# Mixed prefill-and-decode transformer block with pooling, recurrent and two attention mixers

A Trainium2 kernel in raw Bass, and a series of changes to it. Each change is traced through the code, then its result is given.

The kernel runs one transformer block over 512 prompt tokens and 8 decode sequences of 4 tokens, with explicit semaphores and an instruction stream per engine. Weights arrive in chunks of 2048 columns; the Scalar engine makes the rounded part `w_hi`, the Vector engine the remainder `w_lo`, and the Tensor engine multiplies both against activations split the same way into `act_hi` and `act_lo`. Each norm passes square tiles from the Scalar engine to a running sum on the Vector engine, a ones matmul in banks 0 and 1, and back through `rstd`, `normed`, `a_high` and `a_low`. The decode stage streams paged keys and values by DMA, copies scores out of PSUM, exponentiates, transposes and weighs them. Counts on semaphores such as `d_score`, `d_pt`, `d_av` and `d_y` order that stage, and `end_stage` is a barrier between stages.

## The inputs

The reference program's inputs, by name, type and shape:

~~~text
x_prompt: float32 [1, 512, 2048]
x_sample: float32 [8, 4, 2048]
cache_fox_kv: float32 [1, 160, 128, 2, 8, 64]
cache_fox_logf: float32 [1, 160, 128, 8]
cache_sb_kv: float32 [1, 160, 128, 2, 8, 64]
state_pool: float32 [1, 8, 15, 512]
state_conv: float32 [1, 8, 3, 512]
state_lru: float32 [1, 8, 512]
page_table: int32 [8, 16]
norm1_g: float32 [1, 2048]
w_in: float32 [1, 2048, 4616]
pool_w: float32 [1, 4, 128, 128]
pool_scale: float32 [1, 512]
conv_w: float32 [1, 4, 512]
conv_b: float32 [1, 512]
lru_wa: float32 [1, 8, 64, 64]
lru_ba: float32 [1, 512]
lru_wx: float32 [1, 8, 64, 64]
lru_bx: float32 [1, 512]
lru_lambda: float32 [1, 512]
fox_bf: float32 [1, 8]
fox_q_g: float32 [1, 64]
fox_k_g: float32 [1, 64]
out_g: float32 [1, 2048]
w_out: float32 [1, 2048, 2048]
norm2_g: float32 [1, 2048]
w_up: float32 [1, 2048, 8192]
w_down: float32 [1, 8192, 2048]
~~~

## The kernel

This version passes the check below. Parts that the changes do not touch are left out, as marked.

~~~python
from contextlib import ExitStack
import numpy as np
import concourse.bass as bass
from concourse import mybir
F32 = mybir.dt.float32
F32R = mybir.dt.float32r
I32 = mybir.dt.int32
ALU = mybir.AluOpType
ACT = mybir.ActivationFunctionType
AX_X = mybir.AxisListType.X
P = 128
D_MODEL, D_GROUP, D_FF = 2048, 512, 8192
SEQ, DEC_BATCH, DEC_SEQ = 512, 8, 4
NEW = DEC_BATCH * DEC_SEQ
TOK = SEQ + NEW
HALF = TOK // 2
PAGE, PAST = 128, 2048
PAGES = PAST // PAGE
POOL_PAGES = 160
HEADS, HEAD_DIM = 8, 64
PAIRS = HEADS // 2
KEYS = PAST + NEW
KT = D_MODEL // P
GT = D_GROUP // P
ROWS = 32
POOL_MAX, CONV_W = 16, 4
LRU_C = 8.0
EPS = 1e-6
MASKED = -1.0e30
CHUNK = 2048
IN_GROUPS, OUT_GROUPS, FF_CHUNKS = 9, 4, 16
C_IN = 1
C_OUT = C_IN + 4 * IN_GROUPS
C_MLP = C_OUT + 4 * OUT_GROUPS
CHUNKS = C_MLP + 8 * FF_CHUNKS
U_POOL, X_LRU, G_LRU, FQ, FK, FV, SQ, SK, SV = range(9)
Y_POOL, Y_LRU, Y_SB, Y_FOX = U_POOL, X_LRU, G_LRU, FQ
_W = [("norm1", 16), ("norm2", 16), ("out_g", 16), ("pool_scale", 4), ("conv_w", 16), ("conv_b", 4),
# ... lines 39 to 43 left out
N_PARAM = _at
_K = [("ident", P), ("ones", P), ("same_head", P), ("fox_mask", P), ("sb_mask", P),
# ... lines 46 to 50 left out
N_CONST = _at
def build_step(nc, xT, weights, params, consts, neg_head, neg_seq, pool_w, lru_w, state_pool,
# ... lines 53 to 55 left out
    BASE = 16512
    A_CONST = BASE
    A_RAW = A_CONST + 8192
    A_PROJ = A_RAW + 6 * CHUNK * 4
    SLOT = GT * TOK * 4
    A_ACT = A_PROJ + IN_GROUPS * SLOT
    A_END = 229344
    A_KEEP = A_END - 29824
    def at(name, shape, dt, offset):
        return nc.alloc_sbuf_tensor_at(name, shape, dt, offset=offset)
    class Region:
        def __init__(self, start, end):
            self.next, self.end = start, end
        def take(self, name, shape, dt=F32):
            size = int(np.prod(shape[1:])) * 4
            t = at(name, shape, dt, self.next)
            self.next += (size + 31) // 32 * 32
            assert self.next <= self.end, (name, self.next, self.end)
            return t
# ... lines 75 to 128 left out
    stat = r.take("stat", [P, 3, 4])
    c_prompt = r.take("c_prompt", [HEADS, SEQ])
    r = Region(A_PROJ + G_LRU * SLOT, A_PROJ + (G_LRU + 1) * SLOT)
    sq_tmp = [r.take(f"sq_tmp{i}", [P, TOK]) for i in range(2)]
    rs_tmp = [r.take(f"rs_tmp{i}", [P, TOK]) for i in range(2)]
    r = Region(A_PROJ + 4 * SLOT, A_KEEP)
    k_ring = r.take("k_ring", [P, 2, 4, PAIRS, PAGE])
    v_ring = r.take("v_ring", [P, PAGES, D_GROUP])
    s_fox = r.take("s_fox", [P, KEYS])
    s_z = r.take("s_z", [P, KEYS])
    s_l = r.take("s_l", [P, KEYS])
    s_r = r.take("s_r", [P, KEYS])
    p_t = r.take("p_t", [P, 2, 4, P])
    o_sb = r.take("o_sb", [P, P])
    q_now = [r.take(f"q_now{x}", [P, PAIRS, ROWS]) for x in range(2)]
    neg_now = r.take("neg_now", [DEC_BATCH * HEADS, P])
    dstat = r.take("dstat", [P, 4])
    hid_hi = at("hid_hi", [P, 2, GT, TOK], F32R, A_PROJ)
    hid_lo = at("hid_lo", [P, 2, GT, TOK], F32R, A_PROJ + 2 * SLOT)
    x_res = at("x_res", [P, KT, TOK], F32, A_PROJ + 4 * SLOT)
    r = Region(A_PROJ + 8 * SLOT, A_ACT)
    n2_tmp = [r.take(f"n2_tmp{i}", [P, TOK]) for i in range(4)]
    bank = ctx.enter_context(nc.psum_tensor("bank", [P, 8, 512], F32))
    def pair_of(n):
        q = n % 4
        return bank[:, 2 * q:2 * q + 2, 0:HALF]
    def cc(name, a=0, n=1):
        return const[:, CONST[name] + a:CONST[name] + a + n]
    ident, ones, same_head = cc("ident", 0, P), cc("ones", 0, P), cc("same_head", 0, P)
    def pcol(name, k=0):
        return par[:, PARAM[name] + k:PARAM[name] + k + 1]
    D_NBA, D_NBX, D_SPL, D_FQ = 0, 4, 8, 12
    D_LE = 16
    def sem(name):
        return ctx.enter_context(nc.semaphore(name))
# ... lines 164 to 221 left out
    s_diff = sem("s_diff")
    f_pt, s_pt = sem("f_pt"), sem("s_pt")
    f_ptsb, s_ptsb = sem("f_ptsb"), sem("s_ptsb")
    f_av, s_av = sem("f_av"), sem("s_av")
    f_y, s_y = sem("f_y"), sem("s_y")
    q_staged, s_staged = sem("q_staged"), sem("s_staged")
    k_loaded = [sem(f"k_loaded{i}") for i in range(2)]
    v_loaded = [sem(f"v_loaded{i}") for i in range(4)]
    ld_ready = sem("ld_ready")
    d_rinv = sem("d_rinv")
    d_sp = sem("d_sp")
    d_sum = sem("d_sum")
    d_score = sem("d_score")
    d_copied = sem("d_copied")
    d_max = sem("d_max")
# ... lines 237 to 240 left out
    d_pt = sem("d_pt")
    d_ptsb = sem("d_ptsb")
    d_av = sem("d_av")
    d_o = sem("d_o")
    d_ot = sem("d_ot")
    d_y = sem("d_y")
    xr_in = sem("xr_in")
    sq_in = sem("sq_in")
    hid_h = sem("hid_h")
    hid_l = sem("hid_l")
    n_outs = [0]
    class Own:
        def __init__(self, eng, s):
            self.eng, self.s, self.n = eng, s, 0
        def then(self, ins):
            ins.then_inc(self.s, 1)
            self.n += 1
            return self.n
        def wait(self, n=None):
            self.eng.wait_ge(self.s, self.n if n is None else n)
    ENGINES = 5
    def end_stage(eng, n):
        eng.sem_inc(stage_end, 1)
        eng.wait_ge(stage_end, ENGINES * n)
    def load_chunk(sp, c0, i=0, step=0):
        if not (c0 < 2 and step == 0):
            sp.wait_ge(w_low, c0 - 1 + step * i)
        sp.dma_start(w_raw[c0 % 2][:], weights[bass.ds(c0 + step * i, 1)].rearrange("a p n -> (a p) n")
                     ).then_inc(w_loaded[c0 % 2], 16)
    def high_part(act, c0, i=0, step=0):
        act.wait_ge(w_loaded[c0 % 2], 16 * (c0 // 2 + 1) + 8 * step * i)
        if not (c0 < 2 and step == 0):
            act.wait_ge(strips, 4 * (c0 - 1) + 4 * step * i)
        nc.scalar.activation(w_hi[c0 % 2][:], w_raw[c0 % 2][:], ACT.Copy).then_inc(w_high, 1)
    def low_part(dve, c0, i=0, step=0):
        dve.wait_ge(w_high, c0 + 1 + step * i)
        nc.vector.tensor_tensor(w_lo[c0 % 2][:], w_raw[c0 % 2][:], w_hi[c0 % 2][:].bitcast(F32),
                                ALU.subtract).then_inc(w_low, 1)
    def multiply(pe, c0, rhs_hi, rhs_lo, first, last, i=0, step=0, tile0=None, split=None):
        if split:
            pe.wait_ge(a_low, split)
        pe.wait_ge(w_low, c0 + 1 + step * i)
        hi = w_hi[c0 % 2][:].rearrange("p (k n) -> p k n", k=4)
        lo = w_lo[c0 % 2][:].rearrange("p (k n) -> p k n", k=4)
        for m in range(4):
            n, per = tile0
            n += m
            out = pair_of(n)
            if first:
                pe.wait_ge(evac_a, n + 1 + per * i)
                pe.wait_ge(evac_b, n + 1 + per * i)
            for k in range(4):
                cols = slice(m * P, m * P + P)
                begin, end = first and k == 0, last and k == 3
                for h in range(2):
                    t = slice(h * HALF, h * HALF + HALF)
                    nc.tensor.matmul(out[:, h], hi[:, k, cols], rhs_hi[:, k, t], start=begin, stop=False)
                for h in range(2):
                    t = slice(h * HALF, h * HALF + HALF)
                    nc.tensor.matmul(out[:, h], hi[:, k, cols], rhs_lo[:, k, t], start=False, stop=False)
                for h in range(2):
                    t = slice(h * HALF, h * HALF + HALF)
                    ins = nc.tensor.matmul(out[:, h], lo[:, k, cols], rhs_hi[:, k, t], start=False, stop=end)
            ins.then_inc(strips, 1)
    def square_tiles(act, src, t0, tiles, tmp, k0, ready):
        for t in tiles:
            k = k0 + t
            ready(act, t)
            if t >= t0 + 2:
                act.wait_ge(summed, k - 1)
            elif t0 > 0:
                act.wait_ge(a_low, k - 1)
            nc.scalar.activation(tmp[t % 2][:], src(t), ACT.Square).then_inc(squares, 1)
    def norm_act(act, own, src, jobs, tmp, k0, j0, ready, between=None, squared=False):
        for j, (t0, n) in enumerate(jobs):
            if not squared:
# ... lines 317 to 326 left out
            own.wait()
            nc.scalar.activation(rs, rs, ACT.Exp, scale=-0.5).then_inc(rstd, 1)
            for t in range(t0, t0 + n):
                act.wait_ge(normed, k0 + t + 1)
                nc.scalar.activation(act_hi[:, t], tmp[t % 2][:], ACT.Copy).then_inc(a_high, 1)
    def sum_tiles(dve, t0, tiles, tmp, k0):
        for t in tiles:
            dve.wait_ge(squares, k0 + t + 1)
            if t == t0:
                nc.vector.tensor_copy(tmp[2][:], tmp[t % 2][:]).then_inc(summed, 1)
            else:
                dve.wait_ge(summed, k0 + t)
                nc.vector.tensor_tensor(tmp[2][:], tmp[2][:], tmp[t % 2][:], ALU.add).then_inc(summed, 1)
    def norm_dve(dve, src, gain, jobs, tmp, k0, j0, between=None, summed_up=False):
        for j, (t0, n) in enumerate(jobs):
            if not summed_up:
                if j > 0:
                    dve.wait_ge(sums_out, j0 + j)
                sum_tiles(dve, t0, range(t0, t0 + n), tmp, k0)
            if between:
                between()
            dve.wait_ge(rstd, j0 + j + 1)
            dve.wait_ge(summed, k0 + t0 + n)
            def low(t):
                dve.wait_ge(a_high, k0 + t + 1)
                nc.vector.tensor_tensor(act_lo[:, t], tmp[t % 2][:], act_hi[:, t].bitcast(F32),
                                        ALU.subtract).then_inc(a_low, 1)
            for t in range(t0, t0 + n):
                if t >= t0 + 2:
                    dve.wait_ge(a_low, k0 + t - 1)
                nc.vector.scalar_tensor_tensor(out=tmp[t % 2][:], in0=src(t), scalar=gain(t), in1=tmp[3][:],
                                               op0=ALU.mult, op1=ALU.mult).then_inc(normed, 1)
                if t > t0:
                    low(t - 1)
            low(t0 + n - 1)
            dve.wait_ge(a_low, k0 + t0 + n)
    def norm_pe(pe, jobs, tmp, k0, j0):
        for j, (t0, n) in enumerate(jobs):
            pe.wait_ge(summed, k0 + t0 + n)
            if j0 + j > 0:
                pe.wait_ge(rstd, j0 + j)
            for h in range(2):
                ins = nc.tensor.matmul(bank[:, h, 0:HALF], ones, tmp[2][:, h * HALF:h * HALF + HALF],
                                       start=True, stop=True)
            ins.then_inc(sums_out, 1)
    NORM1 = [(0, KT)]
    NORMY = [(GT * g, GT) for g in range(4)]
    NORM2 = [(0, KT)]
    y_slot = [Y_POOL, Y_LRU, Y_FOX, Y_SB]
    def y_src(t):
        return proj[:, y_slot[t // GT], t % GT]
    T_OUT = 1 + 4 * IN_GROUPS
    T_MLP = T_OUT + 4 * OUT_GROUPS
    T_LAST = T_MLP + 20 * FF_CHUNKS - 16
    UNITS = 4 * HEADS
    block = ctx.enter_context(nc.Block())
    @block.sync
    def _(sp):
# ... lines 385 to 423 left out
        for b in range(DEC_BATCH):
            sp.dma_start(log_decay[HEADS * b:HEADS * b + HEADS, PAST + DEC_SEQ * b:PAST + DEC_SEQ * b + DEC_SEQ],
                         logit[:, SEQ + DEC_SEQ * b:SEQ + DEC_SEQ * b + DEC_SEQ]).then_inc(table_in, 16)
        sp.wait_ge(outs, 16 * n_outs[0])
        sp.wait_ge(table_in, 16 * 8)
        end_stage(sp, 3)
        sp.dma_start(ids[:], page_ids).then_inc(table_in, 16)
        sp.wait_ge(table_in, 16 * 9)
        def load_keys(b, x, cache, first):
            for blk in range(4):
                for j in range(4):
                    page = sp.value_load(ids[0:1, bass.ds(PAGES * b + 4 * blk + j, 1)], min_val=0, max_val=POOL_PAGES - 1)
                    if j == 0 and not (first and blk < 2):
                        sp.wait_ge(d_score, 10 * b + 5 * x + (blk - 1 if blk >= 2 else blk - 2))
                    sp.dma_start(k_ring[:, blk % 2, j].rearrange("p h k -> p (h k)"),
                                 cache[bass.ds(page, 1)].rearrange("a p n -> (a p) n")).then_inc(k_loaded[blk % 2], 16)
        load_keys(0, 0, fox_k, True)
        load_keys(0, 1, sb_k, False)
        with sp.Fori(1, DEC_BATCH) as b:
            load_keys(b, 0, fox_k, False)
            load_keys(b, 1, sb_k, False)
        end_stage(sp, 4)
        for q in range(4):
            sp.dma_start(x_res[:, 4 * q:4 * q + 4], xT[:, 4 * q:4 * q + 4]).then_inc(xr_in, 16)
        with sp.Fori(0, (CHUNKS - C_OUT - 2) // 2) as i:
            load_chunk(sp, C_OUT + 2, i, 2)
            load_chunk(sp, C_OUT + 3, i, 2)
        if (CHUNKS - C_OUT) % 2:
            load_chunk(sp, CHUNKS - 1)
        for q in range(4):
            sp.wait_ge(evac_b, 4 + T_LAST + 4 * (q + 1))
            sp.dma_start(y_out[:, 4 * q:4 * q + 4], x_res[:, 4 * q:4 * q + 4]).then_inc(outs, 16)
            n_outs[0] += 1
        sp.wait_ge(outs, 16 * n_outs[0])
    @block.gpsimd
    def _(pool):
        own = Own(pool, pool_own)
        pool.wait_ge(consts_in, 32)
        end_stage(pool, 1)
        PRE = POOL_MAX - 1
        own.then(nc.gpsimd.memset(psum_a[:, 0:POOL_MAX], 0.0))
        own.then(nc.gpsimd.memset(psum_b[:, 0:POOL_MAX], 0.0))
        pool.wait_ge(small_in, 16 * 5)
        nc.gpsimd.tensor_copy(ext_pool[:, :, :, PRE:],
                              proj[:, U_POOL, :, SEQ:].rearrange("p g (b t) -> p g b t", b=DEC_BATCH)
                              ).then_inc(ext_ready, 1)
        for g in range(GT):
            w = 2 ** (g + 1)
            u = proj[:, U_POOL, g]
            if g >= 2:
                pool.wait_ge(gate_mm, 8 + g - 1)
            d = pool_d[g % 2]
            own.wait()
            own.then(nc.gpsimd.tensor_copy(psum_a[:, POOL_MAX:], u[:, 0:SEQ]))
            own.wait()
            pool.wait_ge(ext_ready, 2)
            own.then(nc.gpsimd.tensor_copy(pseq_a[:], ext_pool[:, g]))
            a, b, sa, sb_ = psum_a, psum_b, pseq_a, pseq_b
# ... lines 482 to 497 left out
            own.wait()
            nc.gpsimd.tensor_tensor(d[:], d[:], u, ALU.subtract).then_inc(pool_diff, 1)
        pool.wait_ge(pool_diff, GT)
        end_stage(pool, 2)
        own.then(nc.gpsimd.memset(log_decay[:, PAST:], 0.0))
# ... lines 503 to 505 left out
        pool.sem_inc(q_cleared, 1)
        pool.dma_start(idx[:], page_rows).then_inc(lf_gather, 16)
        pool.wait_ge(lf_gather, 16)
        own.then(nc.gpsimd.tensor_scalar(idx[:], idx[:], float(HEADS), par[0:DEC_BATCH * HEADS, PARAM["head_row"]:PARAM["head_row"] + 1],
                                         ALU.mult, ALU.add))
        own.wait()
        for j in range(PAGES):
            nc.gpsimd.indirect_dma_start(log_decay[:, PAGE * j:PAGE * j + PAGE], None, logf_cache,
                                         bass.IndirectOffsetOnAxis(ap=idx[:, j:j + 1], axis=0)).then_inc(lf_gather, 16)
        pool.wait_ge(lf_gather, 16 * (PAGES + 1))
        pool.sem_inc(lf_rows, 1)
        end_stage(pool, 3)
        def load_values(b, x, cache, first):
            for blk in range(4):
                for j in range(4):
                    page = pool.value_load(ids[0:1, bass.ds(PAGES * b + 4 * blk + j, 1)], min_val=0, max_val=POOL_PAGES - 1)
                    if j == 0 and not first:
                        pool.wait_ge(d_av, 10 * b + 5 * x + blk - 4)
                    pool.dma_start(v_ring[:, 4 * blk + j], cache[bass.ds(page, 1)].rearrange("a p n -> (a p) n")
                                 ).then_inc(v_loaded[blk], 16)
        def stage(b, first):
            if not first:
                pool.wait_ge(d_score, 10 * b - 5)
            nc.gpsimd.tensor_copy(q_now[0][:], q_pad[0][:, bass.ds(b, 1)].rearrange("p a h r -> p (a h) r")
                                  ).then_inc(q_staged, 1)
            nc.gpsimd.tensor_copy(neg_now[:], neg_seq_sb[:, bass.ds(b * P, P)]).then_inc(q_staged, 1)
            if not first:
                load_values(b - 1, 1, sb_v, False)
                pool.wait_ge(d_score, 10 * b)
            nc.gpsimd.tensor_copy(q_now[1][:], q_pad[1][:, bass.ds(b, 1)].rearrange("p a h r -> p (a h) r")
                                  ).then_inc(s_staged, 1)
            load_values(b, 0, fox_v, first)
        pool.wait_ge(table_in, 16 * 9)
        stage(0, True)
        with pool.Fori(1, DEC_BATCH) as b:
            stage(b, False)
        load_values(DEC_BATCH - 1, 1, sb_v, False)
        end_stage(pool, 4)
    @block.scalar
    def _(act):
        own = Own(act, act_own)
        def f(out, in_, func, **kw):
            return nc.scalar.activation(out, in_, func, **kw)
        act.sem_inc(evac_a, 4)
        act.wait_ge(consts_in, 32)
        def first_parts():
            high_part(act, 0)
            high_part(act, 1)
        norm_act(act, own, lambda t: x_in[:, t], NORM1, n1_tmp, 0, 0,
                 lambda e, t: e.wait_ge(x_loaded[t // 4], 16), first_parts)
        act.wait_ge(strips, 4)
        f(logit[:, 0:HALF], bank[0:HEADS, 0, 0:HALF], ACT.Copy).then_inc(evac_a, 1)
        high_part(act, 2)
        with act.Fori(0, IN_GROUPS) as g:
            for j in range(4):
# ... lines 561 to 565 left out
                high_part(act, C_IN + j + 2, g, 4)
        act.wait_ge(evac_a, 4 + T_OUT)
        act.wait_ge(w_high, C_OUT + 2)
        end_stage(act, 1)
        e1 = derived[:, 16:20]
# ... lines 571 to 594 left out
        for g in range(GT):
            act.wait_ge(gate_mm, 8 + g + 1)
            f(proj[:, Y_POOL, g].rearrange("p (h t) -> p h t", h=2), pair_of(g), ACT.Copy,
              scale=pcol("pool_scale", g)).then_inc(gate_read, 1)
        act.wait_ge(gate_read, 12)
        end_stage(act, 2)
        lf_e = rs_tmp[0][0:HEADS]
        own.then(f(lf_e, logit[:], ACT.Abs, bias=par[0:HEADS, PARAM["fox_b"]:PARAM["fox_b"] + 1]))
        own.wait()
        own.then(f(lf_e, lf_e, ACT.Exp, scale=-1.0))
        own.wait()
        f(lf_e, lf_e, ACT.Ln, bias=1.0).then_inc(lf_ln, 1)
        act.wait_ge(new_lf, 1)
        def v_store(n):
            act.wait_ge(v_turned, n + 1)
            x, tt = divmod(n, 5)
            if tt < 4:
                f(v_tok[x][:, tt], bank[:, 4 + n % 4], ACT.Copy).then_inc(v_stored, 1)
            else:
                f(v_new[x][:], bank[0:NEW, 4 + n % 4], ACT.Copy).then_inc(v_stored, 1)
        for t in range(8):
            src = proj[:, (FQ, FK)[t // 4], t % 4]
# ... lines 617 to 623 left out
            rs = rs_tmp[t % 2][:].rearrange("p (h t) -> p h t", h=2)
            own.then(f(rs, bank[:, 2 * (t % 2):2 * (t % 2) + 2, 0:HALF], ACT.Ln, scale=1.0 / HEAD_DIM, bias=EPS))
            own.wait()
            f(rs, rs, ACT.Exp, scale=-0.5).then_inc(head_rs, 1)
        v_store(8)
        v_store(9)
        nc.scalar.preload_act_table_set("natural_log_exp_and_others")
        for i in range(UNITS + 4):
            if i < UNITS:
                n = (i % 4 + 1) * P
                act.wait_ge(f_max, i + 1)
                if i >= 3:
                    act.wait_ge(f_pt, i - 2)
# ... lines 637 to 660 left out
                  ).then_inc(s_y, 1)
        act.wait_ge(s_y, UNITS)
        end_stage(act, 3)
        def fox_exp(b):
            act.wait_ge(d_max, b + 1)
            f(s_fox[:], s_fox[:], ACT.Exp, bias=dstat[:, 0:1], accum_out=dstat[:, 1:2]).then_inc(d_exp, 1)
        def sb_logs(b, base, per):
            act.wait_ge(d_copied, 10 * b + 10)
            s = act_own
            f(s_l[:], s_z[:], ACT.Abs).then_inc(s, 1)
            act.wait_ge(s, base + 1 + per)
            f(s_l[:], s_l[:], ACT.Exp, scale=-1.0).then_inc(s, 1)
            act.wait_ge(s, base + 2 + per)
            f(s_l[:], s_l[:], ACT.Ln, bias=1.0).then_inc(d_ln, 1)
        def sb_weights(b):
            act.wait_ge(d_diff, b + 1)
            f(s_z[:], s_z[:], ACT.Exp).then_inc(d_wgt, 1)
        def turn_store(b, x, first=False):
            for g in range(5):
                G = 10 * b + 5 * x + g
                act.wait_ge(d_pt, G + 1)
                if g >= 2:
                    act.wait_ge(d_av, G - 1)
                elif not first:
                    act.wait_ge(d_av, G - 2 * g)
                if g < 4:
                    f(p_t[:, g % 2], bank[:, 5 + g % 2].rearrange("p (j r) -> p j r", j=4), ACT.Copy).then_inc(d_ptsb, 1)
                else:
                    f(p_t[0:NEW, 0, 0], bank[0:NEW, 5, 0:P], ACT.Copy).then_inc(d_ptsb, 1)
        base = own.n
        fox_exp(0)
        sb_logs(0, base, 0)
        turn_store(0, 0, True)
        sb_weights(0)
        with act.Fori(1, DEC_BATCH) as b:
            fox_exp(b)
            turn_store(b - 1, 1)
            sb_logs(b, base, 2 * b)
            turn_store(b, 0)
            sb_weights(b)
        turn_store(DEC_BATCH - 1, 1)
        own.n = base + 2 * DEC_BATCH
        act.wait_ge(d_ptsb, 10 * DEC_BATCH)
        end_stage(act, 4)
        norm_act(act, own, y_src, NORMY, n2_tmp, KT, 1, lambda e, t: None)
        for g in range(OUT_GROUPS):
            for j in range(4):
                high_part(act, C_OUT + 4 * g + j + 2)
            square_tiles(act, lambda t: x_res[:, t], 0, range(4 * g, 4 * g + 4), n2_tmp, 2 * KT,
                         lambda e, t: e.wait_ge(evac_b, 4 + T_OUT + t + 1))
        norm_act(act, own, lambda t: x_res[:, t], NORM2, n2_tmp, 2 * KT, 5, None, squared=True)
        def up(c0, t0, h0_, slot, i=0, step=0):
            per = 20 * step // 8
            hp = step // 2
            for j in range(4):
                if j == 3:
                    def relu(m):
                        act.wait_ge(strips, 4 * (c0 + 3) + m + 1 + 4 * step * i)
                        if not (h0_ + m < 2 and step == 0):
                            act.wait_ge(sq_in, h0_ + m - 1 + hp * i)
                        r2 = n2_tmp[m % 2][:].rearrange("p (h t) -> p h t", h=2)
                        out = pair_of(t0 + m)
                        f(r2[:, 0], out[:, 0], ACT.Relu).then_inc(evac_a, 1)
                        f(r2[:, 1], out[:, 1], ACT.Relu).then_inc(evac_b, 1)
                    def high(m):
                        act.wait_ge(sq_in, h0_ + m + 1 + hp * i)
                        f(hid_hi[:, slot, m], n2_tmp[2 + m % 2][:], ACT.Copy).then_inc(hid_h, 1)
                    relu(0)
                    for m in range(1, 4):
                        relu(m)
                        high(m - 1)
                    high(3)
                if not (c0 + j + 2 >= CHUNKS and step == 0):
                    high_part(act, c0 + j + 2, i, step)
        def down(c0, i=0, step=0):
            for j in range(4):
                if not (c0 + j + 2 >= CHUNKS and step == 0):
                    high_part(act, c0 + j + 2, i, step)
# ... lines 739 to 748 left out
    def _(dve):
# ... lines 750 to 753 left out
        def first_parts():
            low_part(dve, 0)
            low_part(dve, 1)
# ... lines 757 to 760 left out
        with dve.Fori(0, IN_GROUPS) as g:
            for j in range(4):
# ... lines 763 to 767 left out
                low_part(dve, C_IN + j + 2, g, 4)
        dve.wait_ge(evac_b, 4 + T_OUT)
        dve.wait_ge(w_low, C_OUT + 2)
        end_stage(dve, 1)
        PRE = CONV_W - 1
# ... lines 773 to 789 left out
            def tap(k):
                return par[:, PARAM["conv_w"] + 4 * k + g:PARAM["conv_w"] + 4 * k + g + 1]
# ... lines 792 to 827 left out
        def by_seq(t):
            return t[:, :, SEQ:].rearrange("p g (b t) -> p g b t", b=DEC_BATCH)
# ... lines 830 to 835 left out
        def row(t):
            return t[:].rearrange("p g b t -> p (g b t)")
# ... lines 838 to 858 left out
        dve.wait_ge(lf_ln, 1)
        v.tensor_tensor(logit[:], sq_tmp[1][0:HEADS], rs_tmp[0][0:HEADS], ALU.subtract).then_inc(new_lf, 1)
        dve.wait_ge(new_lf, 1)
        v.tensor_tensor_scan(c_prompt[:], ones[0:HEADS, 0:1].to_broadcast([HEADS, SEQ]), logit[:, 0:SEQ], 0.0,
# ... lines 863 to 879 left out
        for i in range(UNITS + 4):
            if i < UNITS:
                n = (i % 4 + 1) * P
                dve.wait_ge(f_score, i + 1)
                v.tensor_reduce(stat[:, i % 3, 0:1], bank[:, i % 2, 0:n], AX_X, ALU.max, negate=True).then_inc(f_max, 1)
            if 2 <= i < UNITS + 2:
                k = i - 2
# ... lines 887 to 891 left out
            if 1 <= i <= UNITS:
# ... lines 893 to 905 left out
                own.wait()
                v.tensor_tensor(a, z, c, ALU.subtract).then_inc(s_diff, 1)
            if 3 <= i < UNITS + 3:
                k = i - 3
# ... lines 910 to 923 left out
        v.tensor_tensor_scan(log_decay[:], ones[0:n_rows, 0:1].to_broadcast([n_rows, KEYS]), log_decay[:], 0.0,
                             ALU.mult, ALU.add).then_inc(ld_ready, 1)
        def copy_scores(b, x, first=False):
            dst = (s_fox, s_z)[x]
            if not first:
                dve.wait_ge(d_pt, 10 * b + 5 * x - 5)
            for blk in range(5):
                dve.wait_ge(d_score, 10 * b + 5 * x + blk + 1)
                n = 512 if blk < 4 else NEW
                v.tensor_copy(dst[:, 512 * blk:512 * blk + n], bank[:, blk, 0:n]).then_inc(d_copied, 1)
            dve.wait_ge(d_copied, 10 * b + 5 * x + 5)
        def fox_max(b):
            v.tensor_reduce(dstat[:, 0:1], s_fox[:], AX_X, ALU.max, negate=True).then_inc(d_max, 1)
        def sb_sums(b):
            dve.wait_ge(d_ln, b + 1)
            v.scalar_tensor_tensor(out=s_l[:], in0=s_z[:], scalar=0.0, in1=s_l[:], op0=ALU.max, op1=ALU.add
                                   ).then_inc(d_sp, 1)
            dve.wait_ge(d_sp, b + 1)
            v.tensor_tensor_scan(s_r[:, ::-1], ones[:, 0:1].to_broadcast([P, KEYS]), s_l[:, ::-1], 0.0,
                                 ALU.mult, ALU.add).then_inc(d_sum, 1)
            dve.wait_ge(d_sum, b + 1)
            v.tensor_tensor(s_z[:], s_z[:], s_r[:], ALU.subtract).then_inc(d_diff, 1)
        def out_rows(b, x, first=False):
            u = 2 * b + x
            if x == 0:
                dve.wait_ge(d_exp, b + 1)
                v.reciprocal(dstat[:, 2:3], dstat[:, 1:2]).then_inc(d_rinv, 1)
                dve.wait_ge(d_rinv, b + 1)
            dve.wait_ge(d_av, 5 * u + 5)
            if not first:
                dve.wait_ge(d_ot, u)
            if x == 0:
                v.tensor_scalar(o_sb[:], bank[:, 7, 0:P], dstat[:, 2:3], None, ALU.mult).then_inc(d_o, 1)
            else:
                v.tensor_copy(o_sb[:], bank[:, 7, 0:P]).then_inc(d_o, 1)
        def out_features(b, x):
            dve.wait_ge(d_ot, 2 * b + x + 1)
            turned = bank[:, 7, P:2 * P].rearrange("p (a r) -> p a r", a=PAIRS)
            for h in range(2):
                o = HEAD_DIM * h
                v.tensor_copy(proj[o:o + HEAD_DIM, (Y_FOX, Y_SB)[x], :, bass.ds(SEQ + DEC_SEQ * b, DEC_SEQ)],
                              turned[o:o + HEAD_DIM, :, DEC_SEQ * h:DEC_SEQ * h + DEC_SEQ]).then_inc(d_y, 1)
# ... lines 966 to 970 left out
        with dve.Fori(1, DEC_BATCH) as b:
            copy_scores(b, 0)
            fox_max(b)
            out_features(b - 1, 0)
            out_rows(b - 1, 1)
            copy_scores(b, 1)
            sb_sums(b)
            out_features(b - 1, 1)
            out_rows(b, 0)
        out_features(DEC_BATCH - 1, 0)
        out_rows(DEC_BATCH - 1, 1)
        out_features(DEC_BATCH - 1, 1)
        dve.wait_ge(d_y, 4 * DEC_BATCH)
        end_stage(dve, 4)
        norm_dve(dve, y_src, lambda t: pcol("out_g", t), NORMY, n2_tmp, KT, 1)
        def add_to_x(c0, t0, first_tile, i=0, step=0):
            for m in range(4):
                n = t0 + m
                x = x_res[:, first_tile + m]
                dve.wait_ge(strips, 4 * c0 + m + 1 + 4 * step * i)
                dve.wait_ge(evac_b, n + 1 + step * 40 // 16 * i)
                for h, free in enumerate((evac_a, evac_b)):
                    t = slice(h * HALF, h * HALF + HALF)
                    v.tensor_tensor(x[:, t], x[:, t], pair_of(n)[:, h], ALU.add).then_inc(free, 1)
        dve.wait_ge(xr_in, 64)
        for g in range(OUT_GROUPS):
            c = C_OUT + 4 * g
            for j in range(4):
                if j == 3:
                    add_to_x(c + 3, T_OUT + 4 * g, 4 * g)
                low_part(dve, c + j + 2)
            sum_tiles(dve, 0, range(4 * g, 4 * g + 4), n2_tmp, 2 * KT)
        norm_dve(dve, lambda t: x_res[:, t], lambda t: pcol("norm2", t), NORM2, n2_tmp, 2 * KT, 5, summed_up=True)
        def up(c0, t0, h0_, slot, i=0, step=0):
            hp, per = step // 2, step * 40 // 16
            for j in range(4):
                if j == 3:
                    def square(m):
                        dve.wait_ge(evac_b, 4 + t0 + m + 1 + per * i)
                        if not (h0_ + m < 2 and step == 0):
                            dve.wait_ge(hid_l, h0_ + m - 1 + hp * i)
                        v.tensor_tensor(n2_tmp[2 + m % 2][:], n2_tmp[m % 2][:], n2_tmp[m % 2][:], ALU.mult
                                        ).then_inc(sq_in, 1)
                    def low(m):
                        dve.wait_ge(hid_h, h0_ + m + 1 + hp * i)
                        v.tensor_tensor(hid_lo[:, slot, m], n2_tmp[2 + m % 2][:], hid_hi[:, slot, m].bitcast(F32),
                                        ALU.subtract).then_inc(hid_l, 1)
                    square(0)
                    for m in range(1, 4):
                        square(m)
                        low(m - 1)
                    low(3)
                if not (c0 + j + 2 >= CHUNKS and step == 0):
                    low_part(dve, c0 + j + 2, i, step)
        def down(c0, t0, i=0, step=0):
            for j in range(4):
                add_to_x(c0 + j, t0 + 4 * j, 4 * j, i, step)
                if not (c0 + j + 2 >= CHUNKS and step == 0):
                    low_part(dve, c0 + j + 2, i, step)
# ... lines 1030 to 1037 left out
        down(CHUNKS - 4, T_LAST)
    @block.tensor
    def _(pe):
        mm = nc.tensor.matmul
        pe.wait_ge(consts_in, 32)
        norm_pe(pe, NORM1, n1_tmp, 0, 0)
        pe.wait_ge(w_low, 1)
        hi = w_hi[0][:].rearrange("p (k n) -> p k n", k=KT)
        lo = w_lo[0][:].rearrange("p (k n) -> p k n", k=KT)
        for k in range(KT):
            pe.wait_ge(a_low, k + 1)
            for w, a in ((hi, act_hi), (hi, act_lo), (lo, act_hi)):
                for h in range(2):
                    last = k == KT - 1 and w is lo
                    ins = mm(bank[:, h, 0:HALF], w[:, k], a[:, k, h * HALF:h * HALF + HALF],
                             start=(k == 0 and w is hi and a is act_hi), stop=last)
            if k % 4 == 3:
                ins.then_inc(strips, 1)
        with pe.Fori(0, IN_GROUPS) as g:
            for j in range(4):
                multiply(pe, C_IN + j, act_hi[:, 4 * j:4 * j + 4], act_lo[:, 4 * j:4 * j + 4], j == 0, j == 3,
                         g, 4, (1, 4))
        pe.wait_ge(strips, 4 * C_OUT)
        end_stage(pe, 1)
        pe.wait_ge(small_in, 16 * 5)
# ... lines 1063 to 1077 left out
        def turn_values(n):
            x, tt = divmod(n, 5)
            if n >= 4:
                pe.wait_ge(v_stored, n - 3)
            rows = P if tt < 4 else NEW
            for ft in range(GT):
                ins = nc.tensor.transpose(bank[0:rows, 4 + n % 4, P * ft:P * ft + P],
                                          proj[:, (FV, SV)[x], ft, P * tt:P * tt + rows], ident)
            ins.then_inc(v_turned, 1)
# ... lines 1087 to 1112 left out
        def turn(k, x):
            src, n = (pf[k % 3], ps[k % 2])[x], k % 4 + 1
            for j in range(n):
                ins = nc.tensor.transpose(bank[:, 4 + x, P * j:P * j + P], src[:, P * j:P * j + P], ident)
            ins.then_inc((f_pt, s_pt)[x], 1)
        def weigh(k, x):
            h, q = divmod(k, 4)
            o = HEAD_DIM * (h % 2)
            src = (ptf, pts)[x][k % 2]
            for j in range(q + 1):
                ins = mm(bank[o:o + HEAD_DIM, 6 + x, 0:P], v_tok[x][:, j, HEAD_DIM * h:HEAD_DIM * h + HEAD_DIM],
                         src[:, P * j:P * j + P], start=(j == 0), stop=(j == q))
            ins.then_inc((f_av, s_av)[x], 1)
# ... lines 1126 to 1157 left out
        def seq_scores(b, x, first=False):
            u = 2 * b + x
            if x == 0:
                pe.wait_ge(q_staged, 2 * b + 2)
            else:
                pe.wait_ge(s_staged, b + 1)
            for blk in range(5):
                n = 512 if blk < 4 else NEW
                if blk < 4:
                    pe.wait_ge(k_loaded[blk % 2], 128 * u + 64 * (blk // 2 + 1))
                if not first:
                    pe.wait_ge(d_copied, 5 * u + blk - 4)
                s = bank[:, blk, 0:n]
                if x == 0:
                    mm(s, neg_now[:], log_decay[:, 512 * blk:512 * blk + n], start=True, stop=False)
                for a in range(PAIRS):
                    rhs = k_ring[:, blk % 2, :, a] if blk < 4 else k_new[x][:, a]
                    ins = mm(bank[ROWS * a:ROWS * a + ROWS, blk, 0:n], q_now[x][:, a], rhs, start=(x == 1),
                             stop=(blk < 4))
                if blk == 4:
                    masks = cc(("fox_new", "sb_new")[x], 0, DEC_BATCH * NEW)
                    ins = mm(s, ident, masks[:, bass.ds(NEW * b, NEW)], start=False, stop=True)
                ins.then_inc(d_score, 1)
        def seq_turn(b, x, g, first):
            G = 10 * b + 5 * x + g
# ... lines 1183 to 1192 left out
                ins = nc.tensor.transpose(bank[0:NEW, 5, 0:P], src[:, PAST:KEYS], ident)
            ins.then_inc(d_pt, 1)
        def seq_weigh(b, x, g, first):
            u = 2 * b + x
            if g < 4:
                pe.wait_ge(d_ptsb, 5 * u + g + (1 if g < 3 else 2))
                pe.wait_ge(v_loaded[g], 64 * (u + 1))
            if g == 0 and not first:
                pe.wait_ge(d_y, 2 * u)
            for j in range(4 if g < 4 else 1):
                for a in range(PAIRS):
                    rows, cols = slice(ROWS * a, ROWS * a + ROWS), slice(P * a, P * a + P)
                    if g < 4:
                        w, vals = p_t[:, g % 2, j, rows], v_ring[:, 4 * g + j, cols]
                    else:
                        w, vals = p_t[0:NEW, 0, 0, rows], v_new[x][:, cols]
                    ins = mm(bank[rows, 7, 0:P], w, vals, start=(g == 0 and j == 0), stop=(g == 4))
            ins.then_inc(d_av, 1)
        def seq_output(b, x, first=False):
            pe.wait_ge(*((d_exp, b + 1) if x == 0 else (d_wgt, b + 1)))
            seq_turn(b, x, 0, first)
            for g in range(1, 5):
                seq_turn(b, x, g, first)
                seq_weigh(b, x, g - 1, first)
            seq_weigh(b, x, 4, first)
        def turn_output(b, x):
            pe.wait_ge(d_o, 2 * b + x + 1)
            nc.tensor.transpose(bank[:, 7, P:2 * P], o_sb[:], ident).then_inc(d_ot, 1)
# ... lines 1221 to 1231 left out
        turn_output(DEC_BATCH - 1, 0)
        seq_output(DEC_BATCH - 1, 1)
        turn_output(DEC_BATCH - 1, 1)
        pe.wait_ge(d_ot, 2 * DEC_BATCH)
        end_stage(pe, 4)
        norm_pe(pe, NORMY, n2_tmp, KT, 1)
        pe.wait_ge(rstd, 5)
        for g in range(OUT_GROUPS):
            for j in range(4):
                multiply(pe, C_OUT + 4 * g + j, act_hi[:, 4 * j:4 * j + 4], act_lo[:, 4 * j:4 * j + 4], j == 0, j == 3,
                         tile0=(T_OUT + 4 * g, 0), split=KT + 4 * (j + 1))
        norm_pe(pe, NORM2, n2_tmp, 2 * KT, 5)
        pe.wait_ge(rstd, 6)
        def up(c0, t0, i=0, step=0):
            for j in range(4):
                multiply(pe, c0 + j, act_hi[:, 4 * j:4 * j + 4], act_lo[:, 4 * j:4 * j + 4], j == 0, j == 3,
                         i, step, (t0, step * 40 // 16), split=2 * KT + 4 * (j + 1))
        def down(c0, t0, h0_, slot, i=0, step=0):
            pe.wait_ge(hid_l, h0_ + 4 + step // 2 * i)
            for j in range(4):
                multiply(pe, c0 + j, hid_hi[:, slot], hid_lo[:, slot], True, True, i, step,
                         (t0 + 4 * j, step * 40 // 16))
        up(C_MLP, T_MLP)
# ... lines 1255 to 1265 left out
    def put(name, a):
        c[:, CONST[name]:CONST[name] + a.shape[1]] = a
# ... lines 1268 to 1287 left out
def kernel(**inputs):
# ... lines 1289 to 1291 left out
    def feature_major(x, lead):
        x = np.moveaxis(x, -1, 0)
        return np.ascontiguousarray(np.swapaxes(x.reshape((-1, P) + x.shape[1:]), 0, 1))
    x = np.concatenate([a["x_prompt"].reshape(SEQ, D_MODEL), a["x_sample"].reshape(NEW, D_MODEL)])
    def tiles(w, n):
        r, c = w.shape
        return w.reshape(r // 512, 4, P, c // n, n).transpose(3, 0, 2, 1, 4).reshape(c // n, r // 512, P, 4 * n)
# ... lines 1299 to 1308 left out
    weights = np.concatenate([logits, tiles(heads, 512).reshape(-1, P, CHUNK),
                              tiles(a["w_out"][0], 512).reshape(-1, P, CHUNK)] + mlp)
    def cols(v):
        return v.reshape(-1, P).T
    pad = np.zeros((P, 1), np.float32)
    pad[:HEADS, 0] = a["fox_bf"][0]
    head_row = (np.arange(P) % HEADS).astype(np.float32)[:, None]
    params = np.concatenate([
        cols(a["norm1_g"][0]), cols(a["norm2_g"][0]), cols(a["out_g"][0]), cols(a["pool_scale"][0]),
        cols(a["conv_w"][0]), cols(a["conv_b"][0]), cols(a["lru_ba"][0]), cols(a["lru_bx"][0]),
        cols(a["lru_lambda"][0]), np.tile(a["fox_q_g"][0], 2)[:, None], np.tile(a["fox_k_g"][0], 2)[:, None],
        pad, head_row], axis=1)
    assert params.shape == (P, N_PARAM)
    def block_diagonal(w):
        out = np.zeros((P, GT, P), np.float32)
        for n in range(8):
            o = 64 * (n % 2)
            out[o:o + 64, n // 2, o:o + 64] = w[n]
        return out
    def cache(c):
        c = c[0]
        k = c[:, :, 0].reshape(-1, PAGE, PAIRS, 2, HEAD_DIM).transpose(0, 3, 4, 2, 1).reshape(-1, P, PAIRS * PAGE)
        return np.ascontiguousarray(k), np.ascontiguousarray(c[:, :, 1].reshape(-1, PAGE, D_GROUP))
# ... lines 1332 to 1354 left out
    args = {k: nc.dram_tensor(k, v.shape, mybir.dt.from_np(v.dtype), kind="ExternalInput").ap() for k, v in arrays.items()}
    args |= {k: nc.dram_tensor(k, s, F32, kind="ExternalOutput").ap() for k, s in shapes.items()}
    build_step(nc, **args)
    got = run_bass_kernel_spmd(nc, [arrays], core_ids=[0]).results[0]
    def tokens_major(y):
        y = np.swapaxes(y, 0, 1)
        return np.moveaxis(y.reshape((-1,) + y.shape[2:]), 0, -1)
# ... lines 1362 to 1365 left out
    def new(v):
        return v[SEQ:].reshape((1, DEC_BATCH, DEC_SEQ) + v.shape[1:])
# ... lines 1368 to 1374 left out
~~~

## The check

Each version is built for the chip and then run in the instruction-level simulator with its race detector on. The run must end, and the outputs must be finite and agree with the reference within bounds. A version can fail by a data race (a PSUM bank conflict among them), a semaphore race, a deadlock, NaN or inf, wrong values, a read of memory that it has not written, or a refusal by the build. The simulator fills memory that was never written with NaN and refuses most reads of bytes that still belong to an earlier tile.

## Change 1, to the kernel above

~~~diff
--- before.py
+++ after.py
@@ -999,8 +999,7 @@
                 if j == 3:
                     add_to_x(c + 3, T_OUT + 4 * g, 4 * g)
                 low_part(dve, c + j + 2)
-            sum_tiles(dve, 0, range(4 * g, 4 * g + 4), n2_tmp, 2 * KT)
-        norm_dve(dve, lambda t: x_res[:, t], lambda t: pcol("norm2", t), NORM2, n2_tmp, 2 * KT, 5, summed_up=True)
+        norm_dve(dve, lambda t: x_res[:, t], lambda t: pcol("norm2", t), NORM2, n2_tmp, 2 * KT, 5)
         def up(c0, t0, h0_, slot, i=0, step=0):
             hp, per = step // 2, step * 40 // 16
             for j in range(4):
@@ -1041,6 +1040,7 @@
         mm = nc.tensor.matmul
         pe.wait_ge(consts_in, 32)
         norm_pe(pe, NORM1, n1_tmp, 0, 0)
+        pe.wait_ge(a_low, KT)
         pe.wait_ge(w_low, 1)
         hi = w_hi[0][:].rearrange("p (k n) -> p k n", k=KT)
         lo = w_lo[0][:].rearrange("p (k n) -> p k n", k=KT)
~~~

The Vector engine's squared-tile sums for the second norm move from the output-projection loop into `norm_dve`, and the Tensor engine waits for all of `a_low` before the logit matmuls. Two things are to be checked: whether `a_low` can reach `KT` without anything those matmuls produce, and whether each `summed` wait in the Scalar engine's `square_tiles` can be met before the Vector engine needs its next `w_high`.

`low(t)` in `norm_dve` raises `a_low` once per tile, sixteen times for `NORM1`, and `KT` is 16. The loop that stays already asks for 16 through `pe.wait_ge(a_low, k + 1)` at k = 15, before the fourth `strips` increment that `act.wait_ge(strips, 4)` needs after `norm_act`. Those matmuls signal through `strips` alone, and `high_part` of chunks 0 and 1 skips its `strips` wait, so no wait printed ahead of `a_low` 16 needs them.

The two earlier norms leave `summed` at 16 + 16 = 32. At the end of output group 0 the Scalar engine squares tiles 0 and 1, then for tile 2 runs `act.wait_ge(summed, k - 1)` with k = 34, so it wants 33. Only `sum_tiles` raises `summed`, and that call now sits in `norm_dve`, behind the Vector engine's whole loop.

The Vector engine leaves group 0 after `low_part` of chunk 42, which needs `w_high` 43. Group 1 opens with chunk 43 and needs 44. The Scalar engine's `high_part` of chunk 43 opens its own group 1, behind the wait for 33. Each engine waits for the other, and `multiply` of chunk 43 never sees `w_low` 44.

Verdict: it deadlocks.

Result: the version deadlocked.

~~~text
DeadlockException: Deadlock detected!
simulate(): machine quiescent with 44 timeline(s) still parked — deadlock:
  core 0 I-13217: parked on SemWait { wait: SyncWait { sync_type: semaphore, id: 96, ant_name: Some("barrier_Pool_Activation_PE_DVE_SP_gather"), wait_mode: sem_ge_imm, wait_value: Some(4), wait_reg: None }, receive_overhead_ns: 8 }
  core 0 I-13368: parked on SemWait { wait: SyncWait { sync_type: semaphore, id: 108, ant_name: Some("w_low"), wait_mode: sem_ge_reg, wait_value: None, wait_reg: Some("SP_tmp_1266") }, receive_overhead_ns: 0 }
  core 0 I-3607: parked on SemWait { wait: SyncWait { sync_type: semaphore, id: 113, ant_name: Some("summed"), wait_mode: sem_ge_imm, wait_value: Some(33), wait_reg: None }, receive_overhead_ns: 8 }
[cut]
~~~

## Change 2, to the kernel above

~~~diff
--- before.py
+++ after.py
@@ -664,19 +664,22 @@
         def fox_exp(b):
             act.wait_ge(d_max, b + 1)
             f(s_fox[:], s_fox[:], ACT.Exp, bias=dstat[:, 0:1], accum_out=dstat[:, 1:2]).then_inc(d_exp, 1)
-        def sb_logs(b, base, per):
+        def sb_logs(b, base, per, first=False):
             act.wait_ge(d_copied, 10 * b + 10)
             s = act_own
             f(s_l[:], s_z[:], ACT.Abs).then_inc(s, 1)
+            turn_store(b, 0, (0, 1), first)
             act.wait_ge(s, base + 1 + per)
             f(s_l[:], s_l[:], ACT.Exp, scale=-1.0).then_inc(s, 1)
+            turn_store(b, 0, (2,), first)
             act.wait_ge(s, base + 2 + per)
             f(s_l[:], s_l[:], ACT.Ln, bias=1.0).then_inc(d_ln, 1)
+            turn_store(b, 0, (3, 4), first)
         def sb_weights(b):
             act.wait_ge(d_diff, b + 1)
             f(s_z[:], s_z[:], ACT.Exp).then_inc(d_wgt, 1)
-        def turn_store(b, x, first=False):
-            for g in range(5):
+        def turn_store(b, x, groups, first=False):
+            for g in groups:
                 G = 10 * b + 5 * x + g
                 act.wait_ge(d_pt, G + 1)
                 if g >= 2:
@@ -689,16 +692,14 @@
                     f(p_t[0:NEW, 0, 0], bank[0:NEW, 5, 0:P], ACT.Copy).then_inc(d_ptsb, 1)
         base = own.n
         fox_exp(0)
-        sb_logs(0, base, 0)
-        turn_store(0, 0, True)
+        sb_logs(0, base, 0, True)
         sb_weights(0)
         with act.Fori(1, DEC_BATCH) as b:
             fox_exp(b)
-            turn_store(b - 1, 1)
+            turn_store(b - 1, 1, range(5))
             sb_logs(b, base, 2 * b)
-            turn_store(b, 0)
             sb_weights(b)
-        turn_store(DEC_BATCH - 1, 1)
+        turn_store(DEC_BATCH - 1, 1, range(5))
         own.n = base + 2 * DEC_BATCH
         act.wait_ge(d_ptsb, 10 * DEC_BATCH)
         end_stage(act, 4)
@@ -974,8 +975,8 @@
             out_features(b - 1, 0)
             out_rows(b - 1, 1)
             copy_scores(b, 1)
+            out_features(b - 1, 1)
             sb_sums(b)
-            out_features(b - 1, 1)
             out_rows(b, 0)
         out_features(DEC_BATCH - 1, 0)
         out_rows(DEC_BATCH - 1, 1)
@@ -1235,17 +1236,17 @@
         pe.wait_ge(d_ot, 2 * DEC_BATCH)
         end_stage(pe, 4)
         norm_pe(pe, NORMY, n2_tmp, KT, 1)
-        pe.wait_ge(rstd, 5)
+        pe.wait_ge(a_low, 2 * KT)
         for g in range(OUT_GROUPS):
             for j in range(4):
                 multiply(pe, C_OUT + 4 * g + j, act_hi[:, 4 * j:4 * j + 4], act_lo[:, 4 * j:4 * j + 4], j == 0, j == 3,
-                         tile0=(T_OUT + 4 * g, 0), split=KT + 4 * (j + 1))
+                         tile0=(T_OUT + 4 * g, 0))
         norm_pe(pe, NORM2, n2_tmp, 2 * KT, 5)
-        pe.wait_ge(rstd, 6)
+        pe.wait_ge(a_low, 3 * KT)
         def up(c0, t0, i=0, step=0):
             for j in range(4):
                 multiply(pe, c0 + j, act_hi[:, 4 * j:4 * j + 4], act_lo[:, 4 * j:4 * j + 4], j == 0, j == 3,
-                         i, step, (t0, step * 40 // 16), split=2 * KT + 4 * (j + 1))
+                         i, step, (t0, step * 40 // 16))
         def down(c0, t0, h0_, slot, i=0, step=0):
             pe.wait_ge(hid_l, h0_ + 4 + step // 2 * i)
             for j in range(4):
~~~

`turn_store` is split by groups and woven into `sb_logs`, `out_features(b - 1, 1)` moves ahead of `sb_sums`, and whole-norm `a_low` waits replace the split waits. Two things are to be checked: whether the `d_pt`, `d_av`, `d_y` and `d_ln` waits form no cycle across the engines, and whether `a_low` at `2 * KT` and `3 * KT` covers every `act_hi`, `act_lo` and `bank` access.

The g = 2 copy of `turn_store(b, 0, ...)` waits for `d_av` 10b + 1, raised by the first `seq_weigh` of that unit. That call needs `d_ptsb` 10b + 1, the g = 0 copy, and `d_y` 4b, which `out_features(b - 1, 1)` completes. The Ln that raises `d_ln` now follows the g = 2 copy, and `sb_sums(b)` waits for it, but `out_features(b - 1, 1)` stands ahead of `sb_sums(b)`. Its `d_ot` 2b needs `out_rows(b - 1, 1)`, earlier on the Vector engine, whose `d_av` 10b is fed by `turn_store(b - 1, 1, range(5))`, ahead of `sb_logs(b)`. `seq_output(b, 0)` starts on `d_exp`, raised before the Abs. No link leads back to `d_ln` b + 1; at b = 0 `first` drops the `d_y` wait.

Each norm raises `a_low` 16 times, so 32 and 48 mean every `act_lo` tile is written, and each `low(t)` had waited for `a_high` of its `act_hi` tile. The last jobs also passed `dve.wait_ge(rstd, j0 + j + 1)`, at 5 and 6, the counts the removed waits asked for. Banks 0 and 1 are free by then.

Verdict: it passes the check.

Result: the version passed the check.

## Change 3, on top of change 2

~~~diff
--- before.py
+++ after.py
@@ -1236,17 +1236,17 @@
         pe.wait_ge(d_ot, 2 * DEC_BATCH)
         end_stage(pe, 4)
         norm_pe(pe, NORMY, n2_tmp, KT, 1)
-        pe.wait_ge(a_low, 2 * KT)
+        pe.wait_ge(rstd, 5)
         for g in range(OUT_GROUPS):
             for j in range(4):
                 multiply(pe, C_OUT + 4 * g + j, act_hi[:, 4 * j:4 * j + 4], act_lo[:, 4 * j:4 * j + 4], j == 0, j == 3,
-                         tile0=(T_OUT + 4 * g, 0))
+                         tile0=(T_OUT + 4 * g, 0), split=KT + 4 * (j + 1))
         norm_pe(pe, NORM2, n2_tmp, 2 * KT, 5)
-        pe.wait_ge(a_low, 3 * KT)
+        pe.wait_ge(rstd, 6)
         def up(c0, t0, i=0, step=0):
             for j in range(4):
                 multiply(pe, c0 + j, act_hi[:, 4 * j:4 * j + 4], act_lo[:, 4 * j:4 * j + 4], j == 0, j == 3,
-                         i, step, (t0, step * 40 // 16))
+                         i, step, (t0, step * 40 // 16), split=2 * KT + 4 * (j + 1))
         def down(c0, t0, h0_, slot, i=0, step=0):
             pe.wait_ge(hid_l, h0_ + 4 + step // 2 * i)
             for j in range(4):
~~~

The Tensor engine again waits on `rstd` before the output and up projections, and on `a_low` per four tiles through `split`, instead of on `a_low` for the whole norm. Two things are to be checked: whether `rstd` at 5 and 6 orders the norm's last `bank` reads before `multiply` overwrites them, and whether each `split` count covers exactly the `act_hi` and `act_lo` tiles that chunk reads.

`norm_pe` puts each job's sums in banks 0 and 1 and, before reusing them, runs `pe.wait_ge(rstd, j0 + j)`: a job's `rstd` increment releases its sums. `NORMY` has j0 = 1 and four jobs, so its last release is 5; `NORM2` has j0 = 5 and one job, so its release is 6. `multiply` starts at tile 37 or 53, banks 2 and 3, and comes to banks 0 and 1 at tiles 40 and 56. Both waits stand before the first `multiply`, so every sum is consumed before its bank is overwritten.

Chunk j reads tiles 4j to 4j + 3. Its `split` is `KT + 4 * (j + 1)`, 20 to 32, or `2 * KT + 4 * (j + 1)`, 36 to 48. `low(t - 1)` is issued in pass t, after `dve.wait_ge(a_low, k0 + t - 1)`, so tile 4j + 4 cannot be counted before tiles 0 to 4j + 3 are done; `NORMY` also closes each job on its full count. `low(t)` itself waited for `a_high` k0 + t + 1. Both operands of all four tiles are complete when `if split:` lets the chunk through.

Verdict: it passes the check.

Result: the version passed the check.

## Change 4, to the kernel above

~~~diff
--- before.py
+++ after.py
@@ -1045,7 +1045,6 @@
         hi = w_hi[0][:].rearrange("p (k n) -> p k n", k=KT)
         lo = w_lo[0][:].rearrange("p (k n) -> p k n", k=KT)
         for k in range(KT):
-            pe.wait_ge(a_low, k + 1)
             for w, a in ((hi, act_hi), (hi, act_lo), (lo, act_hi)):
                 for h in range(2):
                     last = k == KT - 1 and w is lo
@@ -1235,7 +1234,7 @@
         pe.wait_ge(d_ot, 2 * DEC_BATCH)
         end_stage(pe, 4)
         norm_pe(pe, NORMY, n2_tmp, KT, 1)
-        pe.wait_ge(rstd, 5)
+        pe.wait_ge(a_low, 2 * KT)
         for g in range(OUT_GROUPS):
             for j in range(4):
                 multiply(pe, C_OUT + 4 * g + j, act_hi[:, 4 * j:4 * j + 4], act_lo[:, 4 * j:4 * j + 4], j == 0, j == 3,
~~~

The per-tile `a_low` wait leaves the logit matmul loop, and the `rstd` wait before the output projection becomes a wait for `a_low` at `2 * KT`. Two things are to be checked: whether `a_low` at `2 * KT` orders the norm's `bank` reads before `multiply` writes there, and whether the remaining waits order the logit matmuls after the writes of `act_hi` and `act_lo` and the norm's `bank` reads.

`a_low` reaches 32 when all sixteen `NORMY` tiles have had `low(t)`. The last job's tiles come after `dve.wait_ge(rstd, j0 + j + 1)` with j0 = 1 and j = 3, which is 5, the count that the replaced wait named. `multiply` reaches banks 0 and 1 after that, and its `split` values, at most 32, are already met. This place holds.

Before the logit matmuls the Tensor engine now passes `consts_in`, `summed` 16 in `norm_pe`, and `w_low` 1. The first is the constants, the second the squares, and the third is `low_part(dve, 0)`, which touches only `w_raw`, `w_hi` and `w_lo`. `norm_dve` calls its `between`, for this norm `first_parts`, ahead of the `rstd` wait.

`act_hi[:, 0]` needs the sums matmul, then `rstd`, then the Vector engine's `normed`, then the Scalar engine's Copy that raises `a_high`. None of the last three gates the k = 0 matmul, which reads `act_hi` before anything was stored there. The same matmul, with `start=True`, would also overwrite the sums in banks 0 and 1 without waiting for `rstd`; its operand read comes before its result lands.

Verdict: it reads memory that it has not written, or goes out of bounds.

Result: the version read memory that it had not written, or went out of bounds.

~~~text
RuntimeError: Attempt to read data for sbuf tensor act_hi_62 (id: 19) accessed memory that's uninitialized
~~~

## Change 5, on top of change 3

~~~diff
--- before.py
+++ after.py
@@ -132,11 +132,12 @@
     sq_tmp = [r.take(f"sq_tmp{i}", [P, TOK]) for i in range(2)]
     rs_tmp = [r.take(f"rs_tmp{i}", [P, TOK]) for i in range(2)]
     r = Region(A_PROJ + 4 * SLOT, A_KEEP)
-    k_ring = r.take("k_ring", [P, 2, 4, PAIRS, PAGE])
-    v_ring = r.take("v_ring", [P, PAGES, D_GROUP])
+    v_ring = [r.take(f"v_ring{x}", [P, PAGES, D_GROUP]) for x in range(2)]
     s_fox = r.take("s_fox", [P, KEYS])
     s_z = r.take("s_z", [P, KEYS])
     s_l = r.take("s_l", [P, KEYS])
+    r = Region(A_RAW, A_PROJ)
+    k_ring = r.take("k_ring", [P, 4, 4, PAIRS, PAGE])
     s_r = r.take("s_r", [P, KEYS])
     p_t = r.take("p_t", [P, 2, 4, P])
     o_sb = r.take("o_sb", [P, P])
@@ -225,8 +226,8 @@
     f_av, s_av = sem("f_av"), sem("s_av")
     f_y, s_y = sem("f_y"), sem("s_y")
     q_staged, s_staged = sem("q_staged"), sem("s_staged")
-    k_loaded = [sem(f"k_loaded{i}") for i in range(2)]
-    v_loaded = [sem(f"v_loaded{i}") for i in range(4)]
+    k_loaded = [sem(f"k_loaded{i}") for i in range(4)]
+    v_loaded = [[sem(f"v_loaded{x}_{i}") for i in range(4)] for x in range(2)]
     ld_ready = sem("ld_ready")
     d_rinv = sem("d_rinv")
     d_sp = sem("d_sp")
@@ -433,10 +434,10 @@
             for blk in range(4):
                 for j in range(4):
                     page = sp.value_load(ids[0:1, bass.ds(PAGES * b + 4 * blk + j, 1)], min_val=0, max_val=POOL_PAGES - 1)
-                    if j == 0 and not (first and blk < 2):
-                        sp.wait_ge(d_score, 10 * b + 5 * x + (blk - 1 if blk >= 2 else blk - 2))
-                    sp.dma_start(k_ring[:, blk % 2, j].rearrange("p h k -> p (h k)"),
-                                 cache[bass.ds(page, 1)].rearrange("a p n -> (a p) n")).then_inc(k_loaded[blk % 2], 16)
+                    if j == 0 and not first:
+                        sp.wait_ge(d_score, 10 * b + 5 * x + blk - 4)
+                    sp.dma_start(k_ring[:, blk, j].rearrange("p h k -> p (h k)"),
+                                 cache[bass.ds(page, 1)].rearrange("a p n -> (a p) n")).then_inc(k_loaded[blk], 16)
         load_keys(0, 0, fox_k, True)
         load_keys(0, 1, sb_k, False)
         with sp.Fori(1, DEC_BATCH) as b:
@@ -520,9 +521,9 @@
                 for j in range(4):
                     page = pool.value_load(ids[0:1, bass.ds(PAGES * b + 4 * blk + j, 1)], min_val=0, max_val=POOL_PAGES - 1)
                     if j == 0 and not first:
-                        pool.wait_ge(d_av, 10 * b + 5 * x + blk - 4)
-                    pool.dma_start(v_ring[:, 4 * blk + j], cache[bass.ds(page, 1)].rearrange("a p n -> (a p) n")
-                                 ).then_inc(v_loaded[blk], 16)
+                        pool.wait_ge(d_av, 10 * b + 5 * x + blk - 9)
+                    pool.dma_start(v_ring[x][:, 4 * blk + j], cache[bass.ds(page, 1)].rearrange("a p n -> (a p) n")
+                                 ).then_inc(v_loaded[x][blk], 16)
         def stage(b, first):
             if not first:
                 pool.wait_ge(d_score, 10 * b - 5)
@@ -530,16 +531,15 @@
                                   ).then_inc(q_staged, 1)
             nc.gpsimd.tensor_copy(neg_now[:], neg_seq_sb[:, bass.ds(b * P, P)]).then_inc(q_staged, 1)
             if not first:
-                load_values(b - 1, 1, sb_v, False)
                 pool.wait_ge(d_score, 10 * b)
             nc.gpsimd.tensor_copy(q_now[1][:], q_pad[1][:, bass.ds(b, 1)].rearrange("p a h r -> p (a h) r")
                                   ).then_inc(s_staged, 1)
             load_values(b, 0, fox_v, first)
+            load_values(b, 1, sb_v, first)
         pool.wait_ge(table_in, 16 * 9)
         stage(0, True)
         with pool.Fori(1, DEC_BATCH) as b:
             stage(b, False)
-        load_values(DEC_BATCH - 1, 1, sb_v, False)
         end_stage(pool, 4)
     @block.scalar
     def _(act):
@@ -598,6 +598,7 @@
               scale=pcol("pool_scale", g)).then_inc(gate_read, 1)
         act.wait_ge(gate_read, 12)
         end_stage(act, 2)
+        nc.scalar.preload_act_table_set("natural_log_exp_and_others")
         lf_e = rs_tmp[0][0:HEADS]
         own.then(f(lf_e, logit[:], ACT.Abs, bias=par[0:HEADS, PARAM["fox_b"]:PARAM["fox_b"] + 1]))
         own.wait()
@@ -627,7 +628,6 @@
             f(rs, rs, ACT.Exp, scale=-0.5).then_inc(head_rs, 1)
         v_store(8)
         v_store(9)
-        nc.scalar.preload_act_table_set("natural_log_exp_and_others")
         for i in range(UNITS + 4):
             if i < UNITS:
                 n = (i % 4 + 1) * P
@@ -1165,14 +1165,14 @@
             for blk in range(5):
                 n = 512 if blk < 4 else NEW
                 if blk < 4:
-                    pe.wait_ge(k_loaded[blk % 2], 128 * u + 64 * (blk // 2 + 1))
+                    pe.wait_ge(k_loaded[blk], 64 * (u + 1))
                 if not first:
                     pe.wait_ge(d_copied, 5 * u + blk - 4)
                 s = bank[:, blk, 0:n]
                 if x == 0:
                     mm(s, neg_now[:], log_decay[:, 512 * blk:512 * blk + n], start=True, stop=False)
                 for a in range(PAIRS):
-                    rhs = k_ring[:, blk % 2, :, a] if blk < 4 else k_new[x][:, a]
+                    rhs = k_ring[:, blk, :, a] if blk < 4 else k_new[x][:, a]
                     ins = mm(bank[ROWS * a:ROWS * a + ROWS, blk, 0:n], q_now[x][:, a], rhs, start=(x == 1),
                              stop=(blk < 4))
                 if blk == 4:
@@ -1197,14 +1197,14 @@
             u = 2 * b + x
             if g < 4:
                 pe.wait_ge(d_ptsb, 5 * u + g + (1 if g < 3 else 2))
-                pe.wait_ge(v_loaded[g], 64 * (u + 1))
+                pe.wait_ge(v_loaded[x][g], 64 * (b + 1))
             if g == 0 and not first:
                 pe.wait_ge(d_y, 2 * u)
             for j in range(4 if g < 4 else 1):
                 for a in range(PAIRS):
                     rows, cols = slice(ROWS * a, ROWS * a + ROWS), slice(P * a, P * a + P)
                     if g < 4:
-                        w, vals = p_t[:, g % 2, j, rows], v_ring[:, 4 * g + j, cols]
+                        w, vals = p_t[:, g % 2, j, rows], v_ring[x][:, 4 * g + j, cols]
                     else:
                         w, vals = p_t[0:NEW, 0, 0, rows], v_new[x][:, cols]
                     ins = mm(bank[rows, 7, 0:P], w, vals, start=(g == 0 and j == 0), stop=(g == 4))
~~~

`v_ring` gets a buffer per attention kind, `k_ring` grows to four blocks and moves with the smaller decode buffers to `A_RAW`, and the activation-table preload moves earlier. Two things are to be checked: whether the new `d_score`, `d_av`, `k_loaded` and `v_loaded` counts protect each block's reuse, and whether nothing stored from `A_RAW` to `A_PROJ` before the decode stage is needed after it.

Unit u = 2b + x scores block blk as `d_score` number 5u + blk + 1, so the previous unit's is 10b + 5x + blk - 4, exactly what `load_keys` waits for. `v_ring[x]` was last read by unit u - 2, whose `d_av` is 10b + 5x + blk - 9, again the waited count. Loads add 4 × 16 = 64, matching `64 * (u + 1)` for keys and `64 * (b + 1)` for values. Reuse is protected.

From `A_RAW` to `A_PROJ` lie `6 * CHUNK * 4` = 49,152 bytes: two each of `w_raw`, `w_hi` and `w_lo`, 8,192 bytes apiece. `k_ring` takes 32,768 of them, four buffers, and `s_r` to `dstat` run on to 47,264, into the other two. `w_hi[1]` is overwritten wherever it lies.

The input loop's last `high_part` is chunk 1 + 3 + 2 + 32 = 38, and `act.wait_ge(w_high, C_OUT + 2)` closes on it. Chunks 37 and 38 are thus kept, split, across decode. Afterwards loading and splitting resume at `C_OUT + 2`. `multiply` of chunk 37 finds `w_low` 38 already met and reads `w_hi[37 % 2]`, bytes the decode buffers have taken over.

Verdict: it reads memory that it has not written, or goes out of bounds.

Result: the version read memory that it had not written, or went out of bounds.

~~~text
RuntimeError: Attempt to read data for sbuf tensor w_hi1_58 (id: 15) accessed memory that's potentially conflicting with
  - k_ring_125 (line 65, 
~~~
